# A change to a kernel

A Trainium2 kernel in Tile. Each change is traced through the code before it is run; then its result is given, and at the end why.

## The inputs

From the reference program:

~~~python
D_MODEL = 1024
BATCH = 1
SEQ = 512
DEPTH = 1
GRID_W = 64
CTX_LEN = 256
D_CONV = 1024
CONV_WIDTH = 31
N_HEADS = 8
QK_NOPE = 128
QK_ROPE = 64
V_DIM = 128
Q_LORA = 384
KV_LORA = 256
ROPE_THETA = 10000.0
Q_BLOCK = 128
ATTN_SCALE = (QK_NOPE + QK_ROPE) ** -0.5
D_FF = ((8 * D_MODEL // 3 + 255) // 256) * 256
EPS = 1e-6
_OFF_Q = 2 * D_CONV
_OFF_KV = _OFF_Q + Q_LORA
_OFF_KR = _OFF_KV + KV_LORA
_OFF_GATE = _OFF_KR + QK_ROPE
D_IN = _OFF_GATE + 2 * D_MODEL
kernel_name = "hybrid_conformer_mla_dit_block"
_first_inputs = setup_inputs
_narrow_inputs = setup_inputs
~~~

The reference program's inputs, by name, type and shape:

~~~text
x: float32 [1, 512, 1024]
c: float32 [1, 1024]
ctx: float32 [1, 256, 1024]
c_ctx: float32 [1024]
w_mod: float32 [1, 1024, 6144]
b_mod: float32 [1, 6144]
g_mix: float32 [1, 1024]
g_ffn: float32 [1, 1024]
w_in: float32 [1, 1024, 4800]
g_q: float32 [1, 384]
g_kv: float32 [1, 256]
w_uq: float32 [1, 384, 1536]
w_ukv: float32 [1, 256, 2048]
w_o_mla: float32 [1, 1024, 1024]
w_dw: float32 [1, 31, 1024]
b_dw: float32 [1, 1024]
ln_g: float32 [1, 1024]
ln_b: float32 [1, 1024]
w_pw: float32 [1, 1024, 1024]
w_out: float32 [1, 1024, 1024]
w_13: float32 [1, 1024, 5632]
w_2: float32 [1, 2816, 1024]
g_final: float32 [1024]
~~~

## The kernel

This version passes the check below. Parts that the changes do not touch are left out, as marked.

~~~python
import itertools
from contextlib import ExitStack, contextmanager
import numpy as np
import concourse.bass as bass
import concourse.tile as tile
from concourse import mybir
from concourse._compat import with_exitstack
F32 = mybir.dt.float32
F32R = mybir.dt.float32r
AF = mybir.ActivationFunctionType
ALU = mybir.AluOpType
AX = mybir.AxisListType
ET = mybir.EngineType
PSUM = bass.MemoryType.PSUM
P = 128
D = 1024
KD = D // P
S = 512
C = 256
H = 8
TAPS = 31
PAD = TAPS // 2
FF = 2816
KF = FF // P
EPS = 1e-6
WB = 512
NB0 = 2
NB1 = 7
W_BUFS = 6
MODS = (3, 3, 3)
MCOLS = (2, 4, 7)
UPAD = 544
UW = 520
HW = 258
WARM = (34,)
EARLY = 3
SCALE = (128 + 64) ** -0.5
VEC = {}
_off = 0
for _n, _w in (("cs", 16), ("b_mod", 48), ("g_mix", 8), ("g_ffn", 8), ("g_q", 3), ("g_kv", 2),
               ("b_dw", 8), ("ln_g", 8), ("ln_b", 8), ("g_final", 8)):
    VEC[_n] = (_off, _off + _w)
    _off += _w
NVEC = _off
@with_exitstack
def block_kernel(ctx: ExitStack, tc: tile.TileContext, I, out):
    nc = tc.nc
    pe, act, dve, pool, sp = nc.tensor, nc.scalar, nc.vector, nc.gpsimd, nc.sync
    cp = ctx.enter_context(tc.tile_pool(name="cp", bufs=1))
    wp = ctx.enter_context(tc.tile_pool(name="wp", bufs=3))
    ap = ctx.enter_context(tc.tile_pool(name="ap", bufs=58))
    tp = ctx.enter_context(tc.tile_pool(name="tp", bufs=3))
    sm = ctx.enter_context(tc.tile_pool(name="sm", bufs=4))
    bp = ctx.enter_context(tc.tile_pool(name="bp", bufs=4))
    pp = ctx.enter_context(tc.tile_pool(name="pp", bufs=1, space=PSUM))
    dp = ctx.enter_context(tc.tile_pool(name="dp", bufs=1, space=bass.MemoryType.DRAM))
    spill = [dp.tile([P, S], F32, name=f"spill{i}") for i in range(EARLY)]
    gate_ws = [None] * EARLY
    count = [0]
    def nm(s):
        count[0] += 1
        return f"{s}{count[0]}"
    @contextmanager
    def later(offset):
        tc.cur_priority += offset
        yield
        tc.cur_priority -= offset
    def slot(dt=F32, n=512):
        return ap.tile([P, n], dt, tag="act", name=nm("a"))
    def temp(n=512, dt=F32):
        return tp.tile([P, n], dt, tag="tmp", name=nm("t"))
    def small(n, tag="sm"):
        return sm.tile([P, n], F32, tag=f"{tag}{n}", name=nm("s"))
    def pair():
        return (bp.tile([P, 512], F32R, tag="ph", name=nm("ph"), bufs=3),
                bp.tile([P, 512], F32R, tag="pl", name=nm("pl"), bufs=3))
    def split_scaled(src, hi, lo):
        act.activation(hi, src, AF.Copy, scale=SCALE)
        dve.scalar_tensor_tensor(out=lo, in0=src, scalar=SCALE, in1=hi.bitcast(F32), op0=ALU.mult, op1=ALU.subtract)
    def split(src, hi, lo):
        act.copy(hi, src)
        dve.tensor_tensor(out=lo, in0=src, in1=hi.bitcast(F32), op=ALU.subtract)
    def load_w(src, n=1024):
        raw = wp.tile([P, n], F32, tag="wr", name=nm("wr"))
        sp.dma_start(out=raw, in_=src)
        return raw
    def w_slots(n):
        return tuple([wp.tile([P, WB], F32R, tag=t, name=nm(t), bufs=W_BUFS)[:, 0:min(WB, n - a)] for a in range(0, n, WB)]
                     for t in ("wh", "wl"))
    def wc(tiles, o, n=P):
        return tiles[o // WB][:, o % WB:o % WB + n]
    def w_hi(w, raw):
        for i, h in enumerate(w[0]):
            act.copy(h, raw[:, i * WB:i * WB + h.shape[-1]])
    def w_lo(w, raw, eng=None):
        for i, (h, l) in enumerate(zip(*w)):
            (eng or dve).tensor_tensor(out=l, in0=raw[:, i * WB:i * WB + h.shape[-1]], in1=h.bitcast(F32), op=ALU.subtract)
    def split_w(raw, n=1024, eng=None):
        w = w_slots(n)
        w_hi(w, raw)
        w_lo(w, raw, eng)
        return w
    def wtile(src, n=1024):
        return split_w(load_w(src, n), n)
    def mm3(ps, wh, wl, ah, al, first, last):
        pe.matmul(ps, lhsT=wh, rhs=ah, start=first, stop=False)
        pe.matmul(ps, lhsT=wh, rhs=al, start=False, stop=False)
        pe.matmul(ps, lhsT=wl, rhs=ah, start=False, stop=last)
    def gemm(ps, w, acts, sl=slice(None)):
        wh, wl = w
        n = len(acts)
        for k, (ah, al) in enumerate(acts):
            mm3(ps, wc(wh, k * P), wc(wl, k * P), ah[:, sl], al[:, sl], k == 0, k == n - 1)
    vec = cp.tile([P, NVEC], F32, name="vec")
    sp.dma_start(out=vec, in_=I["vec"])
    cst = cp.tile([P, 1152], F32, name="cst")
    ident, cos_t, sin_t = cst[:, 0:128], cst[:, 128:640], cst[:, 640:1152]
    stackr = cp.tile([P, 512], F32R, name="stackr")
    def v(name, i=None, n=1):
        a, b = VEC[name]
        return vec[:, a:b] if i is None else vec[:, a + i:a + i + n]
    ones = cp.tile([P, P], F32, name="ones")
    dve.memset(ones, 1.0)
    mhalf = cp.tile([P, 4], F32, name="mhalf")
    dve.memset(mhalf, -0.5)
    sc = cp.tile([P, 16], F32, name="sc")
    act.activation(sc, vec[:, 0:16], AF.Silu)
    bm1 = cp.tile([P, 16], F32, name="bm1")
    dve.tensor_scalar(out=bm1[:, 0:8], in0=v("b_mod", 8, 8), scalar1=1.0, scalar2=None, op0=ALU.add)
    dve.tensor_scalar(out=bm1[:, 8:16], in0=v("b_mod", 32, 8), scalar1=1.0, scalar2=None, op0=ALU.add)
    modc = cp.tile([P, 32], F32, name="modc")
    def rstd_cols(ps, n, nb):
        var = small(nb, "var")
        dve.tensor_scalar(out=var, in0=ps, scalar1=1.0 / n, scalar2=EPS, op0=ALU.mult, op1=ALU.add)
        r = small(nb, "rst")
        pool.tensor_tensor(out=r, in0=var, in1=mhalf[:, 0:nb], op=ALU.pow)
        return r
    def spread(r, nb, psp):
        dg = temp(nb * P)
        dve.tensor_tensor(
            out=dg.rearrange("p (b j) -> p b j", b=nb),
            in0=ident.unsqueeze(1).to_broadcast([P, nb, P]),
            in1=r.unsqueeze(2).to_broadcast([P, nb, P]), op=ALU.mult)
        bc = psp(nb * P)
        pe.matmul(bc, lhsT=ones, rhs=dg, start=True, stop=True)
        return bc
    def colsum(ps, sq, nb, first, last):
        for b in range(nb):
            pe.matmul(ps[:, b:b + 1], lhsT=sq[:, b * P:(b + 1) * P], rhs=ones[:, 0:1],
                      start=first and b == 0, stop=last and b == nb - 1)
    def ps_x(n=512):
        return pp.tile([P, 512], F32, tag="x", name=nm("px"), bufs=4)[:, 0:n]
    def ps_s():
        return pp.tile([P, 1024], F32, tag="s", name=nm("ps"), bufs=2)
    hx = [(slot(F32R), slot(F32R)) for _ in range(KD)]
    def wide():
        return bp.tile([P, 768], F32, tag="p", name=nm("p"))
    def mod_steps(c, after, acc):
        acc += [slot(), slot()]
        for kc in range(8):
            for e in range(2):
                md = wide()[:, 0:512]
                dve.tensor_copy(out=md[:, 0:1], in_=after[:, 0:1])
                sp.dma_start(out=md, in_=I["w_mod25"][c, kc, :, e * 512:e * 512 + 512])
                if kc:
                    dve.scalar_tensor_tensor(out=acc[e], in0=md, scalar=sc[:, 2 * kc:2 * kc + 1], in1=acc[e], op0=ALU.mult, op1=ALU.add)
                else:
                    dve.tensor_scalar(out=acc[e], in0=md, scalar1=sc[:, 2 * kc:2 * kc + 1], scalar2=None, op0=ALU.mult)
                yield
    def mod_chunk(c, after):
        acc = []
        pump(mod_steps(c, after, acc), 99)
        return acc
    def mod_cols(c, acc):
        ps = ps_x(8)
        for i in range(8):
            pe.matmul(ps[:, i:i + 1], lhsT=acc[i // 4][:, (i % 4) * P:(i % 4 + 1) * P], rhs=ones[:, 0:1], start=True, stop=True)
        col = modc[:, c * 8:c * 8 + 8]
        dve.tensor_tensor(out=col, in0=ps, in1=bm1[:, 8:16] if c == 2 else v("b_mod", 16 + c * 8, 8), op=ALU.add)
        if c == 0:
            dve.tensor_scalar(out=col, in0=col, scalar1=0.5, scalar2=None, op0=ALU.mult)
        elif c == 2:
            dve.tensor_tensor(out=col, in0=col, in1=v("g_ffn", 0, 8), op=ALU.mult)
    xs, mods, wq, hcs = [], [], [], []
    def md_tile():
        return bp.tile([P, 2 * UW], F32, tag="ur", name=nm("md"), bufs=4)[:, 0:D]
    def row_tile(j):
        t = bp.tile([P, 2 * UPAD], F32, tag="u", name=nm("row"), bufs=2)[:, 0:D]
        sp.dma_start(out=t, in_=I["crow"][:, j * D:j * D + D])
        return t
    def load_md(k):
        t = md_tile()
        sp.dma_start(out=t, in_=I["w_mod1"][k])
        return t
    def load_mod(k):
        t = [slot() for _ in range(2)]
        for j in range(2):
            sp.dma_start(out=t[j], in_=I["w_mod0"][k, :, 512 * j:512 * j + 512])
        mods.append((t, load_md(k)))
        t = wide()[:, 0:384]
        sp.dma_start(out=t, in_=I["w_kv"][k])
        wq.append(t)
    ab = ps_s()
    accx = [ab[:, 0:512], ab[:, 512:1024], ps_x()]
    tiny = ps_x
    def row_dot(md, row, col):
        dve.scalar_tensor_tensor(out=md, in0=md, scalar=1.0, in1=row, op0=ALU.mult, op1=ALU.mult, accum_out=col)
    mod_s = cp.tile([P, 32], F32, name="mod_s")
    def shift_dots(k):
        ps = tiny(2)
        for kc in range(8):
            pe.matmul(ps, lhsT=mods[k][0][kc // 4][:, (kc % 4) * P:(kc % 4 + 1) * P], rhs=sc[:, 2 * kc:2 * kc + 2],
                      start=kc == 0, stop=kc == 7)
        act.copy(mod_s[:, 2 * k:2 * k + 2], ps)
    def scale_dot(k):
        row_dot(mods[k][1], crow, mod_s[:, 16 + k:17 + k])
    def warm(n):
        ps = tiny(P)
        for _ in range(n):
            pe.matmul(ps, lhsT=ones, rhs=ones, start=True, stop=True)
    def shift_scale(k):
        ss = small(2, "ss")
        act.activation(ss[:, 0:1], mod_s[:, 2 * k:2 * k + 1], AF.Identity, bias=v("b_mod", k))
        dve.tensor_scalar(out=ss[:, 1:2], in0=mod_s[:, 16 + k:17 + k], scalar1=bm1[:, k:k + 1], scalar2=v("g_mix", k),
                          op0=ALU.add, op1=ALU.mult)
        return ss
    def pump(it, n):
        for _ in range(n):
            if next(it, it) is it:
                break
    kva, qa, kvac, cw = [], [], [], []
    conv, o_t = [None] * KD, [None] * H
    def mm_steps(ps, w, acts):
        wh, wl = w
        n = len(acts)
        for k, (ah, al) in enumerate(acts):
            a_, b_ = wc(wh, k * P), wc(wl, k * P)
            for i, (l, r) in enumerate(((a_, ah), (a_, al), (b_, ah))):
                pe.matmul(ps, lhsT=l, rhs=r, start=k == 0 and i == 0, stop=k == n - 1 and i == 2)
                yield
    def conv_steps(i, wg=None, wa=None):
        u = bp.tile([P, 2, UPAD], F32R, tag="u", name=nm("u"), bufs=2)
        yield u
        ps = ps_x()
        yield from mm_steps(ps, wg() if wg else wtile(I["w_in"][3 + KD + i]), hx)
        sg = temp()
        act.activation(sg, ps, AF.Tanh, scale=0.5)
        ps = ps_x()
        yield from mm_steps(ps, wa() if wa else wtile(I["w_in"][3 + i]), hx)
        pool.memset(u[:, :, 0:PAD].bitcast(F32), 0.0)
        pool.memset(u[:, :, PAD + S:].bitcast(F32), 0.0)
        dve.scalar_tensor_tensor(out=sg, in0=sg, scalar=1.0, in1=ps, op0=ALU.add, op1=ALU.mult)
        split(sg, u[:, 0, PAD:PAD + S], u[:, 1, PAD:PAD + S])
    def tap_rows(u, g):
        ur = bp.tile([P, 2, UW], F32R, tag="ur", name=nm("ur"), bufs=4)
        for s_ in range(4):
            pool.dma_start(out=ur[32 * s_:32 * s_ + 32].bitcast(F32), in_=u[32 * g:32 * g + 32, :, 8 * s_:8 * s_ + UW].bitcast(F32))
        return ur
    def tap_group(w, ur, g, parts):
        ps = ps_s()
        for q in range(2):
            dst = ps[:, q * 512:q * 512 + HW]
            for m in range(2):
                o = (2 * g + m) * P
                x = 4 * m + HW * q
                mm3(dst, wc(w[0], o), wc(w[1], o), ur[:, 0, x:x + HW], ur[:, 1, x:x + HW], m == 0, m == 1)
        e = bp.tile([P, 2 * HW], F32, tag="e", name=nm("e"), bufs=3)
        act.activation(e.rearrange("p (q n) -> p q n", q=2), ps.rearrange("p (q n) -> p q n", q=2)[:, :, 0:HW], AF.Copy, scale=0.5)
        for j in range(4):
            pool.dma_start(out=parts[j][32 * g:32 * g + 32, :], in_=e[32 * j:32 * j + 32, j:j + S])
    def tap_sum(i, parts):
        a = parts[0]
        conv[i] = a
        dve.scalar_tensor_tensor(out=a, in0=parts[1], scalar=v("b_dw", i), in1=a, op0=ALU.add, op1=ALU.add)
        for t in parts[2:]:
            dve.tensor_tensor(out=a, in0=a, in1=t, op=ALU.add)
    def evac(ps, n=512):
        h, l = slot(F32R), slot(F32R)
        split(ps, h, l)
        return h, l
    vt = {}
    def prep_v(wh, wl, g):
        tiles = []
        for j in range(3):
            ps = ps_x()
            for b in range(2):
                tb = 2 * j + b
                for k in range(2):
                    ah, al = kva[k] if tb < 4 else kvac[k]
                    o = (tb if tb < 4 else tb - 4) * P
                    dst = ps[:, b * 256:(b + 1) * 256]
                    rh, rl = wc(wh, k * 256, 256), wc(wl, k * 256, 256)
                    pe.matmul(dst, lhsT=ah[:, o:o + P], rhs=rh, start=k == 0, stop=False)
                    pe.matmul(dst, lhsT=ah[:, o:o + P], rhs=rl, start=False, stop=False)
                    pe.matmul(dst, lhsT=al[:, o:o + P], rhs=rh, start=False, stop=k == 1)
            tiles.append(evac(ps))
        vt[g] = tiles
    kt = {}
    def prep_kx(wh, wl, base):
        ps = ps_x()
        for k in range(2):
            o = base + k * P
            mm3(ps, wc(wh, o), wc(wl, o), kva[k][0], kva[k][1], k == 0, k == 1)
        return evac(ps)
    def prep_kc(wh, wl, base, h, kx):
        ps = ps_x(C)
        for k in range(2):
            o = base + k * P
            mm3(ps, wc(wh, o), wc(wl, o), kvac[k][0], kvac[k][1], k == 0, k == 1)
        kc = slot(F32R)
        split(ps, kc[:, 0:C], kc[:, C:2 * C])
        kt[h] = (kx, (kc[:, 0:C], kc[:, C:2 * C]))
    qn, qs = {}, {}
    def prep_qn(wh, wl, h):
        ps = ps_x()
        for k in range(3):
            mm3(ps, wc(wh, k * P), wc(wl, k * P), qa[k][0], qa[k][1], k == 0, k == 2)
        qn[h] = slot(F32R), slot(F32R)
        split_scaled(ps, *qn[h])
    def prep_qr(wh, wl):
        ps = ps_x()
        for k in range(3):
            o = 384 + k * P
            mm3(ps, wc(wh, o), wc(wl, o), qa[k][0], qa[k][1], k == 0, k == 2)
        return rope_split(rope_ts(ps))
    def rope_ts(ps):
        ts = []
        for tab in (cos_t, sin_t):
            t = temp()
            dve.tensor_tensor(out=t, in0=ps, in1=tab, op=ALU.mult)
            ts.append(t)
        return ts
    def rope_split(ts):
        o = []
        for t in ts:
            o.append(pair())
            split(t, *o[-1])
        return o
    def rope_sum(ps, terms, e):
        for i, hl in enumerate(terms):
            o = (2 * e + i) * P
            for j, x in enumerate(hl):
                pe.matmul(ps, lhsT=stackr[:, o:o + P], rhs=x, start=i + j == 0, stop=i + j == 2)
    def stack_q(h, terms):
        ps = ps_x()
        rope_sum(ps, terms, h % 2)
        t = slot(F32R)
        act.activation(t, ps, AF.Copy, scale=SCALE)
        dve.scalar_tensor_tensor(out=t[64:128, :], in0=ps[64:128, :], scalar=SCALE, in1=t[64:128, :].bitcast(F32),
                                 op0=ALU.mult, op1=ALU.subtract)
        qs[h] = t
    def prep(h):
        o = h % 2 * D
        n = 640 if o else D
        w = wtile(I["w_uq"][h // 2, :, o:o + n], n)
        if o:
            prep_qn(*w, h)
            kx = prep_kx(*w, n - 256)
            prep_kc(*w, n - 256, h, kx)
            return
        terms = prep_qr(*w)
        prep_qn(*w, h)
        kx = prep_kx(*w, n - 256)
        prep_kc(*w, n - 256, h, kx)
        stack_q(h, terms)
        prep_v(*wtile(I["w_uv"][h // 2], 512), h // 2)
        stack_q(h + 1, terms)
    def scores(h, qb):
        qh, ql = qn[h]
        (kxh, kxl), (kch, kcl) = kt[h]
        s = ps_s()
        q0 = qb * P
        for i, (l, rx_, rc_) in enumerate((
                (qh, kxh, kch), (qh, kxl, kcl), (ql, kxh, kch),
                (qs[h], krh, krc[:, 0:C]), (qs[h], krl, krc[:, C:2 * C]))):
            pe.matmul(s[:, 0:512], lhsT=l[:, q0:q0 + P], rhs=rx_, start=i == 0, stop=i == 4)
            pe.matmul(s[:, 512:768], lhsT=l[:, q0:q0 + P], rhs=rc_, start=i == 0, stop=i == 4)
        nmx = small(1, "nmx")
        dve.reduce_max(nmx, s[:, 0:768], axis=AX.X, negate=True)
        p = wide()
        den = small(1, "den")
        act.activation(p, s[:, 0:768], AF.Exp, bias=nmx, accum_out=den)
        r = small(1, "r")
        dve.reciprocal(r, den)
        act.activation(p, p, AF.Copy, scale=r)
        return p
    def attend(h, ps_, urs):
        g, e = h // 2, h % 2
        po = ps_x()
        w = wtile(I["w_dwx"][h])
        parts = [slot() for _ in range(4)]
        for kb in range(6):
            pt = ps_x()
            for qb in range(4):
                pe.transpose(pt[:, qb * P:(qb + 1) * P], ps_[qb][:, kb * P:(kb + 1) * P], ident)
            ph, pl = pair()
            split(pt, ph, pl)
            vh, vl = vt[g][kb // 2]
            o = (kb % 2) * 256 + e * P
            mm3(po, vh[:, o:o + P], vl[:, o:o + P], ph, pl, kb == 0, kb == 5)
            if 1 <= kb <= 4:
                tap_group(w, urs[kb - 1], kb - 1, parts)
        a = slot()
        act.copy(a, po)
        o_t[h] = a
        return parts
    def gate_steps(i):
        ps = ps_x()
        yield from mm_steps(ps, gate_ws[i], hx)
        t = slot()
        act.activation(t, ps, AF.Tanh, scale=0.5)
        pool.dma_start(out=spill[i], in_=t)
    def gate_w(i, after=None):
        raw = wp.tile([P, D], F32, tag="wr", name=nm("wr"))
        if after is not None:
            act.copy(raw[:, 0:1], after[:, 0:1])
        sp.dma_start(out=raw, in_=I["w_in"][i])
        return split_w(raw)
    def gate(i, after=None, w=None):
        w = w or gate_w(i, after)
        ps = ps_x()
        gemm(ps, w, hx)
        t = slot()
        act.activation(t, ps, AF.Tanh, scale=0.5)
        return t
    sg_mla = [None] * KD
    def gate_mla(i, after=None, w=None):
        sg_mla[i] = gate(19 + KD + i, after, w)
    with tc.manual_schedule(engines={ET.PE, ET.DVE, ET.Activation, ET.Pool, ET.SP}):
        for k in range(KD):
            t = slot()
            sp.dma_start(out=t, in_=I["xT"][:, k, :])
            xs.append(t)
        crow = row_tile(0)
        sp.dma_start(out=ident, in_=I["cst"][:, 0:128])
        for k in range(4):
            load_mod(k)
        ssq = slot()
        for k in range(KD):
            sq = ssq if k == 0 else temp()
            act.activation(sq, xs[k], AF.Square)
            if k:
                dve.tensor_tensor(out=ssq, in0=ssq, in1=sq, op=ALU.add)
        act.activation(crow, crow, AF.Silu)
        warm(WARM[0])
        st = tiny(4)
# ... lines 447 to 455 left out
        for k in range(KD):
# ... lines 457 to 459 left out
            if k == 4:
                WS = [(I["w_qa"][j], D) for j in range(3)] + [(I["w_in"][3 + o], D) for o in (KD, 0, KD + 1, 1)]
                WS += [(I["w_in"][19 + KD - EARLY + i], D) for i in range(EARLY)] + [(I["w_in"][1], D), (I["w_in"][2], D)]
                WS += [(I["w_uq"][0, :, 0:D], D), (I["w_in"][0], D), (I["w_uv"][0], 512)]
                raws, ws, loaded = [load_w(*w_) for w_ in WS[:3]], [], [3]
                sp.dma_start(out=cst[:, 128:1152], in_=I["cst"][:, 128:1152])
                ccrow = row_tile(1)
                mats = slot()
                sp.dma_start(out=mats, in_=I["cst"][:, 1152:1664])
                cs = [slot() for _ in range(4)]
                for j in range(4):
                    sp.dma_start(out=cs[j], in_=I["ctxT"][:, j, :])
                ctxs = [cs[i // 2][:, (i % 2) * C:(i % 2) * C + C] for i in range(KD)]
            hh, hl = hx[k]
            t = temp()
            dve.scalar_tensor_tensor(out=t, in0=xs[k], scalar=ss[:, 1:2], in1=rx if k else bc, op0=ALU.mult, op1=ALU.mult)
            act.activation(hh, t, AF.Identity, bias=ss[:, 0:1])
            if k == 0:
# ... lines 478 to 498 left out
            if k == KD - 1:
                ws.append(split_w(raws.pop(0)))
                raws.append(load_w(*WS[3]))
                loaded[0] = 4
        def squares(srcs, n):
            o = []
            for p_ in srcs:
                sq = slot(n=n)
                act.activation(sq, p_, AF.Square)
                o.append(sq)
            return o
        def added(o):
            for sq in o[1:]:
                dve.tensor_tensor(out=o[0], in0=o[0], in1=sq, op=ALU.add)
            return o[0]
        def diag(r, n):
            dg = slot(n=n)
            dve.tensor_tensor(
                out=dg.rearrange("p (b j) -> p b j", b=n // P),
                in0=ident.unsqueeze(1).to_broadcast([P, n // P, P]),
                in1=r.unsqueeze(2).to_broadcast([P, n // P, P]), op=ALU.mult)
            return dg
        def bcast(dg, n):
            bc = tiny(n)
            pe.matmul(bc, lhsT=ones, rhs=dg, start=True, stop=True)
            o = slot(n=n)
            act.copy(o, bc)
            return o
        def latent_t(srcs, g, bc, dst, n):
            ts = []
            for i, s_ in enumerate(srcs):
                t = slot(n=n)
                dve.scalar_tensor_tensor(out=t, in0=s_, scalar=v(g, i), in1=bc, op0=ALU.mult, op1=ALU.mult)
                act.copy(dst[i][0], t)
                ts.append(t)
            return ts
        def latent_lo(ts, dst):
            for i, t in enumerate(ts):
                dve.tensor_tensor(out=dst[i][1], in0=t, in1=dst[i][0].bitcast(F32), op=ALU.subtract)
# ... lines 538 to 542 left out
        for _ in range(2):
            h_ = slot(F32R)
            kvac.append((h_[:, 0:C], h_[:, C:2 * C]))
        def fill():
            for j in range(3):
                yield from mm_steps(accq[j], ws[j], hx)
            for i in range(2):
                it = conv_steps(i, lambda: ws[3 + 2 * i], lambda: ws[4 + 2 * i])
                us.append(next(it))
                yield from it
            for i in range(EARLY):
                gate_ws[i] = ws[7 + i]
                yield from gate_steps(i)
        def nxt_w(n=1):
            for _ in range(n):
                ws.append(split_w(raws.pop(0), WS[len(ws)][1]))
                if loaded[0] < len(WS):
                    raws.append(load_w(*WS[loaded[0]]))
                    loaded[0] += 1
        def dot():
            k = len(done)
            done.append(k)
            row_dot(mds[k], ccrow, mod_s[:, 24 + k:25 + k])
            if k + 4 < KD:
                mds.append(load_md(k + 4))
        done, us = [], []
        F = fill()
# ... lines 570 to 573 left out
        kq = added(squares(accx[0:2], S))
        pump(F, 9)
        colsum(st_kv, kq, 4, True, True)
        r_kv = rstd_cols(st_kv, 256, 4)
# ... lines 578 to 580 left out
        dg_kv = diag(r_kv, S)
        pump(F, 14)
        bc_kv = bcast(dg_kv, S)
        act.copy(stackr, mats)
        pump(F, 9)
        qq = squares(accq[0:1], S)
        rope_sum(accx[2], tk, 0)
# ... lines 588 to 591 left out
        dve.tensor_tensor(out=krl, in0=accx[2], in1=krh.bitcast(F32), op=ALU.subtract)
        pump(F, 18)
        qq += squares(accq[1:2], S)
        dve.tensor_tensor(out=qq[0], in0=qq[0], in1=qq[1], op=ALU.add)
# ... lines 596 to 598 left out
        dot()
        pump(F, 23)
        qq += squares(accq[2:3], S)
        q2 = slot()
# ... lines 603 to 605 left out
        dot()
        pump(F, 6)
        for i, sq in enumerate(cq):
            colsum(st_c, sq, 2, i == 0, i == KD - 1)
        r_c = rstd_cols(st_c, D, 2)
        dg_c = diag(r_c, C)
        pump(F, 4)
        colsum(st_q, qq[0], 4, True, True)
        r_q = rstd_cols(st_q, 384, 4)
        dot()
        dg_q = diag(r_q, S)
        pump(F, 14)
        bc_q = bcast(dg_q, S)
        tq = latent_t([accq[0], accq[1], q2], "g_q", bc_q, qa, S)
        nxt_w()
        latent_lo(tq, qa)
        dot()
        pump(F, 10)
        rc = bcast(dg_c, C)
        dot()
# ... lines 626 to 628 left out
        dot()
        pump(F, 14)
        ssc = cp.tile([P, 16], F32, name="ssc")
        dve.tensor_tensor(out=ssc[:, 0:8], in0=mod_s[:, 0:16].rearrange("p (k e) -> p k e", e=2)[:, :, 1], in1=v("b_mod", 0, 8), op=ALU.add)
        dve.tensor_tensor(out=ssc[:, 8:16], in0=mod_s[:, 24:32], in1=bm1[:, 0:8], op=ALU.add)
        dve.tensor_tensor(out=ssc[:, 8:16], in0=ssc[:, 8:16], in1=v("g_mix", 0, 8), op=ALU.mult)
        nxt_w()
        pump(F, 24)
        ts = []
        for k in range(KD + 1):
            if k < KD:
                t = temp(C)
                dve.scalar_tensor_tensor(out=t, in0=ctxs[k], scalar=ssc[:, 8 + k:9 + k], in1=rc, op0=ALU.mult, op1=ALU.mult)
                hc = slot(F32R)
                hcs.append((hc[:, 0:C], hc[:, C:2 * C]))
                act.activation(hcs[k][0], t, AF.Identity, bias=ssc[:, k:k + 1])
                ts.append(t)
            if k:
                dve.scalar_tensor_tensor(out=hcs[k - 1][1], in0=ts[k - 1], scalar=ssc[:, k - 1:k], in1=hcs[k - 1][0].bitcast(F32),
# ... lines 648 to 650 left out
            if k:
                pump(F, 6)
        nxt_w()
        pump(F, 12)
        nxt_w()
        pump(F, 12)
        pkv = ps_x()
        gemm(pkv[:, 0:C], ws[10], hcs)
        pump(F, 12)
        gemm(pkv[:, C:2 * C], ws[11], hcs)
        kq = squares([pkv[:, 0:C], pkv[:, C:2 * C]], C)
        nxt_w()
        wu = ws[12]
        kq = added(kq)
        pump(F, 99)
        colsum(st_c2, kq, 2, True, True)
        r_c2 = rstd_cols(st_c2, 256, 2)
        terms = prep_qr(*wu)
        dg_c = diag(r_c2, C)
        nxt_w()
        prep_qn(*wu, 0)
        bc_c = bcast(dg_c, C)
        pkr = ps_x(C)
        gemm(pkr, ws[13], hcs)
        latent_lo(latent_t([pkv[:, 0:C], pkv[:, C:2 * C]], "g_kv", bc_c, kvac, C), kvac)
        nxt_w()
        split(pkr, krc[:, 0:C], krc[:, C:2 * C])
        stack_q(0, terms)
        kx = prep_kx(*wu, 768)
        stack_q(1, terms)
        prep_kc(*wu, 768, 0, kx)
        prep_v(*ws[14], 0)
    parts = None
    for h in range(H):
        urs = [tap_rows(us[h], g) for g in range(4)]
        pr = [scores(h, qb) for qb in range(2)]
        if h < 6:
            it = conv_steps(h + 2)
            us.append(next(it))
            pump(it, 24)
        pr += [scores(h, qb) for qb in range(2, 4)]
        if h < 6:
            pump(it, 99)
        if parts:
            tap_sum(h - 1, parts)
        if h + 1 < H:
            prep(h + 1)
        if h == 6:
            gate_mla(0, o_t[4])
        if h == 7:
            gate_mla(1, o_t[5])
            gate_mla(2, o_t[5])
        parts = attend(h, pr, urs)
    tap_sum(7, parts)
    for i in range(3, KD):
        gate_mla(i, o_t[6])
    if True:
        maccs = [[], [], []]
        mods_it = itertools.chain(*(mod_steps(i, o_t[7], maccs[i]) for i in range(3)))
        tot = slot()
        for i in range(1, KD):
            dve.tensor_tensor(out=tot, in0=conv[0] if i == 1 else tot, in1=conv[i], op=ALU.add)
        sg_conv = [gate(19 + i, o_t[6]) for i in range(2)]
        mean = ps_x()
        pe.matmul(mean, lhsT=ones, rhs=tot, start=True, stop=True)
        ssq = slot()
        for i in range(KD):
            dve.scalar_tensor_tensor(out=conv[i], in0=mean, scalar=-1.0 / D, in1=conv[i], op0=ALU.mult, op1=ALU.add)
            sq = temp() if i else ssq
            act.activation(sq, conv[i], AF.Square)
            if i:
                dve.tensor_tensor(out=ssq, in0=ssq, in1=sq, op=ALU.add)
        for i in range(2, 7 - EARLY):
            sg_conv.append(gate(19 + i, o_t[6]))
            pump(mods_it, MODS[0])
        st = ps_x(4)
        colsum(st, ssq, 4, True, True)
        sg_conv.append(gate(19 + 7 - EARLY, o_t[6]))
        for i in range(EARLY):
            t = slot()
            act.copy(t[:, 0:1], o_t[6][:, 0:1])
            sp.dma_start(out=t, in_=spill[i])
            sg_conv.append(t)
        oa = []
        for h in range(H):
            a, b = slot(F32R), slot(F32R)
            split(o_t[h], a, b)
            oa.append((a, b))
        bc = spread(rstd_cols(st, D, 4), 4, ps_x)
        yc = []
        for i in range(KD):
            dve.tensor_tensor(out=conv[i], in0=conv[i], in1=bc, op=ALU.mult)
            t = temp()
            act.activation(t, conv[i], AF.Silu, bias=v("ln_b", i), scale=v("ln_g", i))
            a, b = slot(F32R), slot(F32R)
            split(t, a, b)
            yc.append((a, b))
        m1 = []
        for i in range(KD):
            w = wtile(I["w_o"][i])
            ps = ps_x()
            gemm(ps, w, oa)
            dve.scalar_tensor_tensor(out=sg_mla[i], in0=sg_mla[i], scalar=1.0, in1=ps, op0=ALU.add, op1=ALU.mult)
            m1.append(sg_mla[i])
            pump(mods_it, MODS[1])
        mg = []
        for i in range(KD):
            w = wtile(I["w_pw"][i])
            ps = ps_x()
            gemm(ps, w, yc)
            t = sg_conv[i]
            dve.scalar_tensor_tensor(out=t, in0=t, scalar=1.0, in1=ps, op0=ALU.add, op1=ALU.mult)
            dve.tensor_tensor(out=t, in0=t, in1=m1[i], op=ALU.add)
            a, b = slot(F32R), slot(F32R)
            split(t, a, b)
            mg.append((a, b))
            pump(mods_it, MODS[2])
            if i in MCOLS:
                mod_cols(MCOLS.index(i), maccs[MCOLS.index(i)])
        HALF = (slice(0, 256), slice(256, 512))
# ... lines 771 to 773 left out
        def out_tile(i, ps, sl, hf):
            dve.scalar_tensor_tensor(out=x2[i][:, sl], in0=ps, scalar=modc[:, i:i + 1], in1=x2[i][:, sl], op0=ALU.mult, op1=ALU.add)
            for q in hf:
                sq = temp(256)
                act.activation(sq, x2[i][:, HALF[q]], AF.Square)
                if i == 0:
                    dve.tensor_copy(out=ssqs[q], in_=sq)
                else:
                    dve.tensor_tensor(out=ssqs[q], in0=ssqs[q], in1=sq, op=ALU.add)
        for i in range(KD):
            t = slot() if i < 5 else bp.tile([P, 2 * UW], F32, tag="ur", name=nm("x2"), bufs=4)[:, 0:S]
            act.copy(t[:, 0:1], m1[0][:, 0:1])
            sp.dma_start(out=t, in_=I["xT"][:, i, :])
            x2.append(t)
        for i in range(5):
            ps = ps_x()
            gemm(ps, wtile(I["w_out"][i]), mg)
            out_tile(i, ps, slice(0, 512), (0, 1))
        wo = {i: wtile(I["w_out"][i]) for i in (5, 6, 7)}
        hx2 = [(slot(F32R), slot(F32R)) for _ in range(KD)]
        gt = []
        def glu(pa, pb):
            a = temp()
            act.activation(a, pa, AF.Silu)
            t = temp()
            dve.tensor_tensor(out=t, in0=pb, in1=a, op=ALU.mult)
            h, l = pair() if len(gt) >= KF - 3 else (slot(F32R), slot(F32R))
            split(t, h, l)
            gt.append((h, l))
        def half(i, q, hooks={}):
            ps = ps_x(256)
            wh, wl = wo[i]
            for k in range(KD):
                if k in hooks:
                    hooks[k]()
                mm3(ps, wc(wh, k * P), wc(wl, k * P), mg[k][0][:, HALF[q]], mg[k][1][:, HALF[q]], k == 0, k == KD - 1)
            return ps
        def half_out(i, q, ps):
            sl = HALF[q]
            dve.scalar_tensor_tensor(out=x2[i][:, sl], in0=ps, scalar=modc[:, i:i + 1], in1=x2[i][:, sl], op0=ALU.mult, op1=ALU.add)
            sq = temp(256)
            act.activation(sq, x2[i][:, sl], AF.Square)
            if i < 7:
                dve.tensor_tensor(out=ssqs[q], in0=ssqs[q], in1=sq, op=ALU.add)
            return sq
        st, bcs, dgs, sq7 = [None, None], [None, None], [None, None], [None, None]
        def n_part(q):
            st[q] = ps_x(2)
            colsum(st[q], ssqs[q], 2, True, False)
        def n_sum(q):
            colsum(st[q], sq7[q], 2, False, True)
        def n_diag(q, r):
            dgs[q] = temp(256)
            dve.tensor_tensor(
                out=dgs[q].rearrange("p (b j) -> p b j", b=2),
                in0=ident.unsqueeze(1).to_broadcast([P, 2, P]),
                in1=r.unsqueeze(2).to_broadcast([P, 2, P]), op=ALU.mult)
        def n_bcast(q):
            bcs[q] = ps_x(256)
            pe.matmul(bcs[q], lhsT=ones, rhs=dgs[q], start=True, stop=True)
        pend = []
        def n_lo():
            if pend:
                q, k, t = pend.pop()
                hh, hl = hx2[k]
                dve.scalar_tensor_tensor(out=hl[:, HALF[q]], in0=t, scalar=modc[:, 8 + k:9 + k], in1=hh[:, HALF[q]].bitcast(F32),
                                         op0=ALU.add, op1=ALU.subtract)
        def n_hx(q, *ks):
            sl = HALF[q]
            for k in ks:
                t = temp(256)
                dve.scalar_tensor_tensor(out=t, in0=x2[k][:, sl], scalar=modc[:, 16 + k:17 + k], in1=bcs[q], op0=ALU.mult, op1=ALU.mult)
                act.activation(hx2[k][0][:, sl], t, AF.Identity, bias=modc[:, 8 + k:9 + k])
                n_lo()
                pend.append((q, k, t))
        def mm_half(ps, w, k, q):
            mm3(ps[:, HALF[q]], wc(w[0], k * P), wc(w[1], k * P), hx2[k][0][:, HALF[q]], hx2[k][1][:, HALF[q]], k == 0, k == KD - 1)
# ... lines 851 to 912 left out
        PARTS = ((0, 8), (8, 16), (16, 22))
        def ff_tile(i, ps, sl, hf):
            dve.scalar_tensor_tensor(out=x2[i][:, sl], in0=ps, scalar=modc[:, 24 + i:25 + i], in1=x2[i][:, sl], op0=ALU.mult, op1=ALU.add)
            for q in hf:
                sq = temp(256)
                act.activation(sq, x2[i][:, HALF[q]], AF.Square)
                if i == 0:
                    dve.tensor_copy(out=ssqs[q], in_=sq)
                else:
                    dve.tensor_tensor(out=ssqs[q], in0=ssqs[q], in1=sq, op=ALU.add)
        def w_2(i):
            return [wtile(I["w_2"][i, :, a * P:b * P], (b - a) * P) for a, b in PARTS]
        def w2_gemm(ps, ws, sl, hooks={}):
            for (a, b), (wh, wl) in zip(PARTS, ws):
                for k in range(a, b):
                    if k in hooks:
                        hooks[k]()
                    o = (k - a) * P
                    mm3(ps, wc(wh, o), wc(wl, o), gt[k][0][:, sl], gt[k][1][:, sl], k == 0, k == KF - 1)
# ... lines 932 to 936 left out
        i = KD - 1
        st, dg, xg = [None, None], [None, None], [slot() for _ in range(KD)]
        def f_part(q):
            st[q] = ps_x(2)
            colsum(st[q], ssqs[q], 2, True, False)
        def f_sum(q, sq):
            colsum(st[q], sq, 2, False, True)
            r = rstd_cols(st[q], D, 2)
            dg[q] = temp(256)
            dve.tensor_tensor(
                out=dg[q].rearrange("p (b j) -> p b j", b=2),
                in0=ident.unsqueeze(1).to_broadcast([P, 2, P]),
                in1=r.unsqueeze(2).to_broadcast([P, 2, P]), op=ALU.mult)
        def f_out(q):
            sl = HALF[q]
            bc = ps_x(256)
            pe.matmul(bc, lhsT=ones, rhs=dg[q], start=True, stop=True)
            for k in range(0, KD, 2):
                t = slot()
                for e in range(2):
                    dve.tensor_tensor(out=t[:, HALF[e]], in0=xg[k + e][:, sl], in1=bc, op=ALU.mult)
                if k < KD - 2:
                    sp.dma_start(out=out[k:k + 2, :, sl].rearrange("k p s -> p k s"), in_=t.rearrange("p (k s) -> p k s", k=2))
                else:
                    for e in range(2):
                        sp.dma_start(out=out[k + e, :, sl], in_=t[:, HALF[e]])
        def f_tile(ps, q):
            sl = HALF[q]
            dve.scalar_tensor_tensor(out=x2[i][:, sl], in0=ps, scalar=modc[:, 24 + i:25 + i], in1=x2[i][:, sl], op0=ALU.mult, op1=ALU.add)
            sq = temp(256)
            act.activation(sq, x2[i][:, sl], AF.Square)
            act.activation(xg[i][:, sl], x2[i][:, sl], AF.Copy, scale=v("g_final", i))
            return sq
        with tc.manual_schedule(engines={ET.PE, ET.DVE, ET.Activation, ET.Pool}):
# ... lines 971 to 973 left out
            for k in range(KD - 1):
                act.activation(xg[k], x2[k], AF.Copy, scale=v("g_final", k))
            ps = ps_x(256)
            w2_gemm(ps, ws, HALF[1], {1: lambda: f_part(0), 4: lambda: f_sum(0, sq), 11: lambda: f_out(0), 18: lambda: f_part(1)})
            f_sum(1, f_tile(ps, 1))
            f_out(1)
def _rope_consts():
    f32 = np.float32
    t = np.arange(S)
    inv = (f32(10000.0) ** (-np.arange(0, 32, 2, dtype=f32) / f32(32))).astype(f32)
    tab = np.zeros((P, 1664), f32)
    for r in range(P):
        pos = (t // 64 if r % 64 < 32 else t % 64).astype(f32)
        ang = (pos * inv[r % 16]).astype(f32)
        tab[r, 128:640] = np.cos(ang)
        tab[r, 640:1152] = np.sin(ang) if r % 32 < 16 else -np.sin(ang)
    tab[:, 0:128] = np.eye(P, dtype=f32)
    i = np.arange(P)
    for e in range(2):
        src = 64 * e + i % 64
        for j, row in enumerate((src, src ^ 16)):
            tab[row, 1152 + (2 * e + j) * P + i] = 1.0
    return tab
def _cols(a):
    a = np.asarray(a).reshape(-1, P)
    return a.T
def _tiles(w):
    k, n = w.shape
    return np.ascontiguousarray(w.reshape(k // P, P, n // P, P).transpose(2, 1, 0, 3)).reshape(n // P, P, k)
def _layout(i):
    i = {n: np.asarray(a) for n, a in i.items()}
    w_in = i["w_in"][0]
    a, g, q, kv, kr, gc, gm = np.split(w_in, [1024, 2048, 2432, 2688, 2752, 3776], axis=1)
    w_kv = np.concatenate([kv, kr, kr], axis=1)
    uq = i["w_uq"][0].reshape(3, P, 4, 2, 192)
    ukv = i["w_ukv"][0].reshape(2, P, H, 2, P)
    qn = uq[..., :P].transpose(3, 2, 1, 0, 4).reshape(2, 4, P, 384)
    qr = uq[..., P:].transpose(2, 1, 0, 3, 4).reshape(4, P, 384)
    uk = ukv[:, :, :, 0].transpose(2, 1, 0, 3).reshape(4, 2, P, 256)
    mod = i["w_mod"][0].reshape(KD, P, 6, KD, P)
    o = {
        "xT": i["x"][0].T.reshape(KD, P, S).transpose(1, 0, 2),
        "ctxT": i["ctx"][0].T.reshape(4, 2, P, C).transpose(2, 0, 1, 3).reshape(P, 4, 2 * C),
        "cst": _rope_consts(),
        "vec": np.concatenate([
            np.stack([_cols(i["c"]), _cols(i["c_ctx"])], axis=2).reshape(P, 16), _cols(i["b_mod"]), _cols(i["g_mix"]), _cols(i["g_ffn"]),
            _cols(i["g_q"]), _cols(i["g_kv"]), _cols(i["b_dw"]), _cols(i["ln_g"]), _cols(i["ln_b"]),
            _cols(i["g_final"])], axis=1),
        "w_dwx": _tap_blocks(i["w_dw"][0]),
        "w_mod0": mod[:, :, 0].transpose(2, 1, 0, 3).reshape(KD, P, D),
        "w_mod1": i["w_mod"][0][:, D:2 * D].T.reshape(KD, P, D),
        "crow": np.broadcast_to(np.concatenate([i["c"].reshape(D), i["c_ctx"].reshape(D)]), (P, 2 * D)),
        "w_mod25": mod[:, :, 2:6].transpose(2, 0, 1, 3, 4).reshape(4, KD, P, D),
        "w_kv": w_kv.reshape(KD, P, 384), "w_qa": _tiles(q),
        "w_in": _tiles(np.concatenate([kr, kr, kv, a, g, gc, gm], axis=1)),
        "w_uq": np.concatenate([qn[0], qr, uk[:, 0], qn[1], uk[:, 1]], axis=2),
        "w_uv": ukv[:, :, :, 1].reshape(2, P, 4, 256).transpose(2, 1, 0, 3).reshape(4, P, 512),
        "w_o": _tiles(i["w_o_mla"][0]),
        "w_pw": _tiles(i["w_pw"][0]),
        "w_out": _tiles(i["w_out"][0]),
        "w_13": _tiles(i["w_13"][0]),
        "w_2": _tiles(i["w_2"][0]),
    }
    return {n: np.ascontiguousarray(x) for n, x in o.items()}
def _tap_blocks(w):
    pad = np.zeros((32, D), np.float32)
    pad[:TAPS] = w
    pad = pad.reshape(4, 2, 4, KD, 4, 32)
    o = np.zeros((KD, 4, 32, 4, 2, 4, 32), np.float32)
    for c in range(32):
        o[:, :, c, :, :, :, c] = pad[..., c].transpose(3, 0, 4, 1, 2)
    return o.reshape(KD, P, D)
SHAPES = {
    "xT": (P, KD, S), "ctxT": (P, 4, 2 * C), "cst": (P, 1664), "vec": (P, NVEC),
    "w_dwx": (KD, P, D), "w_mod0": (KD, P, D), "w_mod1": (KD, P, D), "crow": (P, 2 * D), "w_mod25": (4, KD, P, D), "w_kv": (KD, P, 384), "w_qa": (3, P, D), "w_in": (35, P, D),
    "w_uq": (4, P, 1664), "w_uv": (4, P, 512), "w_o": (KD, P, D), "w_pw": (KD, P, D), "w_out": (KD, P, D),
    "w_13": (2 * KF, P, D), "w_2": (KD, P, FF),
}
def program():
    import concourse.bacc as bacc
    nc = bacc.Bacc("TRN2", target_bir_lowering=False, num_devices=1, dynamic_dma_scratch_size=2048)
    ins = {n: nc.dram_tensor(f"in_{n}_dram", s, F32, kind="ExternalInput").ap() for n, s in SHAPES.items()}
    out = nc.dram_tensor("out_0_dram", (KD, P, S), F32, kind="ExternalOutput").ap()
    with tile.TileContext(nc) as tc:
        block_kernel(tc, ins, out)
    return nc
def kernel(**inputs):
    from concourse.bass_utils import run_bass_kernel_spmd
    arrays = {f"in_{n}_dram": a for n, a in _layout(inputs).items()}
    r = run_bass_kernel_spmd(program(), [arrays], core_ids=[0])
    got = r.results[0]["out_0_dram"]
    return np.ascontiguousarray(got.reshape(D, S).T).reshape(1, S, D)
~~~

## The check

Each version is built for the chip and then run in the instruction-level simulator with its race detector on. The run must end, and the outputs must be finite and agree with the reference within bounds. A version can fail by a data race, a semaphore race, a deadlock, NaN or inf, wrong values, a read of memory that it has not written, or a refusal by the build. The simulator fills memory that was never written with NaN and refuses most reads of bytes that still belong to an earlier tile. Tile gives a tile its slot at its first write; tiles of one tag take their slots in the order in which the code first writes them, while other ready work may be reordered; a deadlock over slots is found when the kernel is built.

## Change 1, to the kernel above

~~~diff
--- before.py
+++ after.py
@@ -34,6 +34,9 @@
 HW = 258
 WARM = (34,)
 EARLY = 3
+DV = (0, 2, 5)
+STAPS, PTAPS, KTAPS = 1, 2, 1
+GATES = {4: (0,), 6: (1,), 7: (2, 3)}
 SCALE = (128 + 64) ** -0.5
 VEC = {}
 _off = 0
@@ -48,7 +51,7 @@
     pe, act, dve, pool, sp = nc.tensor, nc.scalar, nc.vector, nc.gpsimd, nc.sync
     cp = ctx.enter_context(tc.tile_pool(name="cp", bufs=1))
     wp = ctx.enter_context(tc.tile_pool(name="wp", bufs=3))
-    ap = ctx.enter_context(tc.tile_pool(name="ap", bufs=58))
+    ap = ctx.enter_context(tc.tile_pool(name="ap", bufs=57))
     tp = ctx.enter_context(tc.tile_pool(name="tp", bufs=3))
     sm = ctx.enter_context(tc.tile_pool(name="sm", bufs=4))
     bp = ctx.enter_context(tc.tile_pool(name="bp", bufs=4))
@@ -112,7 +115,9 @@
         for k, (ah, al) in enumerate(acts):
             mm3(ps, wc(wh, k * P), wc(wl, k * P), ah[:, sl], al[:, sl], k == 0, k == n - 1)
     vec = cp.tile([P, NVEC], F32, name="vec")
+    wd = cp.tile([P, len(DV), 32], F32, name="wd")
     sp.dma_start(out=vec, in_=I["vec"])
+    sp.dma_start(out=wd, in_=I["w_dwc"])
     cst = cp.tile([P, 1152], F32, name="cst")
     ident, cos_t, sin_t = cst[:, 0:128], cst[:, 128:640], cst[:, 640:1152]
     stackr = cp.tile([P, 512], F32R, name="stackr")
@@ -184,8 +189,10 @@
     xs, mods, wq, hcs = [], [], [], []
     def md_tile():
         return bp.tile([P, 2 * UW], F32, tag="ur", name=nm("md"), bufs=4)[:, 0:D]
+    def pads(tag):
+        return bp.tile([P, 2, UPAD], F32R, tag=tag, name=nm(tag), bufs=1)
     def row_tile(j):
-        t = bp.tile([P, 2 * UPAD], F32, tag="u", name=nm("row"), bufs=2)[:, 0:D]
+        t = pads(("u", "y")[j]).bitcast(F32).rearrange("p a b -> p (a b)")[:, 0:D]
         sp.dma_start(out=t, in_=I["crow"][:, j * D:j * D + D])
         return t
     def load_md(k):
@@ -239,7 +246,7 @@
                 pe.matmul(ps, lhsT=l, rhs=r, start=k == 0 and i == 0, stop=k == n - 1 and i == 2)
                 yield
     def conv_steps(i, wg=None, wa=None):
-        u = bp.tile([P, 2, UPAD], F32R, tag="u", name=nm("u"), bufs=2)
+        u = None if i in DV else pads("u")
         yield u
         ps = ps_x()
         yield from mm_steps(ps, wg() if wg else wtile(I["w_in"][3 + KD + i]), hx)
@@ -247,10 +254,37 @@
         act.activation(sg, ps, AF.Tanh, scale=0.5)
         ps = ps_x()
         yield from mm_steps(ps, wa() if wa else wtile(I["w_in"][3 + i]), hx)
+        if i in DV:
+            if not ys:
+                ys.append(pads("y").bitcast(F32))
+            u = ys[0][:, DV.index(i) % 2]
+            if DV.index(i) < 2:
+                pool.memset(u[:, 0:PAD], 0.0)
+                pool.memset(u[:, PAD + S:], 0.0)
+            dve.scalar_tensor_tensor(out=sg, in0=sg, scalar=1.0, in1=ps, op0=ALU.add, op1=ALU.mult)
+            act.activation(u[:, PAD:PAD + S], sg, AF.Copy, scale=0.5)
+            line.append(dve_taps(i, u))
+            return
         pool.memset(u[:, :, 0:PAD].bitcast(F32), 0.0)
         pool.memset(u[:, :, PAD + S:].bitcast(F32), 0.0)
         dve.scalar_tensor_tensor(out=sg, in0=sg, scalar=1.0, in1=ps, op0=ALU.add, op1=ALU.mult)
         split(sg, u[:, 0, PAD:PAD + S], u[:, 1, PAD:PAD + S])
+    ys, line = [], []
+    def dve_taps(i, u):
+        n = DV.index(i)
+        a = slot()
+        conv[i] = a
+        for t in range(TAPS):
+            w = wd[:, n, t:t + 1]
+            if t == 0:
+                dve.tensor_scalar(out=a, in0=u[:, 0:S], scalar1=w, scalar2=v("b_dw", i), op0=ALU.mult, op1=ALU.add)
+            else:
+                dve.scalar_tensor_tensor(out=a, in0=u[:, t:t + S], scalar=w, in1=a, op0=ALU.mult, op1=ALU.add)
+            yield
+    def taps(n):
+        for _ in range(n):
+            while line and next(line[0], line) is line:
+                line.pop(0)
     def tap_rows(u, g):
         ur = bp.tile([P, 2, UW], F32R, tag="ur", name=nm("ur"), bufs=4)
         for s_ in range(4):
@@ -384,11 +418,12 @@
         dve.reciprocal(r, den)
         act.activation(p, p, AF.Copy, scale=r)
         return p
-    def attend(h, ps_, urs):
+    def attend(h, ps_, i, urs):
         g, e = h // 2, h % 2
         po = ps_x()
-        w = wtile(I["w_dwx"][h])
-        parts = [slot() for _ in range(4)]
+        if urs:
+            w = wtile(I["w_dwx"][i])
+            parts = [slot() for _ in range(4)]
         for kb in range(6):
             pt = ps_x()
             for qb in range(4):
@@ -398,12 +433,13 @@
             vh, vl = vt[g][kb // 2]
             o = (kb % 2) * 256 + e * P
             mm3(po, vh[:, o:o + P], vl[:, o:o + P], ph, pl, kb == 0, kb == 5)
-            if 1 <= kb <= 4:
+            if urs and 1 <= kb <= 4:
                 tap_group(w, urs[kb - 1], kb - 1, parts)
+            taps(KTAPS)
         a = slot()
         act.copy(a, po)
         o_t[h] = a
-        return parts
+        return (i, parts) if urs else None
     def gate_steps(i):
         ps = ps_x()
         yield from mm_steps(ps, gate_ws[i], hx)
@@ -680,29 +716,33 @@
         stack_q(1, terms)
         prep_kc(*wu, 768, 0, kx)
         prep_v(*ws[14], 0)
-    parts = None
+    parts, wait = None, None
+    cur = (1, us[1])
     for h in range(H):
-        urs = [tap_rows(us[h], g) for g in range(4)]
-        pr = [scores(h, qb) for qb in range(2)]
-        if h < 6:
-            it = conv_steps(h + 2)
-            us.append(next(it))
-            pump(it, 24)
-        pr += [scores(h, qb) for qb in range(2, 4)]
-        if h < 6:
-            pump(it, 99)
+        i, u = cur or (None, None)
+        urs = [tap_rows(u, g) for g in range(4)] if cur else None
+        pr = []
+        it = conv_steps(h + 2) if h < 6 else iter(())
+        u = next(it, None)
+        cur = (h + 2, u) if h < 6 and h + 2 not in DV else None
+        for qb in range(4):
+            pr.append(scores(h, qb))
+            taps(STAPS)
+            if qb == 1:
+                pump(it, 24)
+        pump(it, 99)
         if parts:
-            tap_sum(h - 1, parts)
+            tap_sum(*parts)
         if h + 1 < H:
             prep(h + 1)
-        if h == 6:
-            gate_mla(0, o_t[4])
-        if h == 7:
-            gate_mla(1, o_t[5])
-            gate_mla(2, o_t[5])
-        parts = attend(h, pr, urs)
-    tap_sum(7, parts)
-    for i in range(3, KD):
+            taps(PTAPS)
+        for j in GATES.get(h, ()):
+            gate_mla(j, o_t[max(h - 2, 0)] if h > 1 else None)
+        parts = attend(h, pr, i, urs)
+    if parts:
+        tap_sum(*parts)
+    taps(99)
+    for i in range(sum(len(g) for g in GATES.values()), KD):
         gate_mla(i, o_t[6])
     if True:
         maccs = [[], [], []]
@@ -1020,6 +1060,7 @@
             _cols(i["g_q"]), _cols(i["g_kv"]), _cols(i["b_dw"]), _cols(i["ln_g"]), _cols(i["ln_b"]),
             _cols(i["g_final"])], axis=1),
         "w_dwx": _tap_blocks(i["w_dw"][0]),
+        "w_dwc": np.pad(i["w_dw"][0].reshape(TAPS, KD, P)[:, list(DV)].transpose(2, 1, 0), ((0, 0), (0, 0), (0, 1))),
         "w_mod0": mod[:, :, 0].transpose(2, 1, 0, 3).reshape(KD, P, D),
         "w_mod1": i["w_mod"][0][:, D:2 * D].T.reshape(KD, P, D),
         "crow": np.broadcast_to(np.concatenate([i["c"].reshape(D), i["c_ctx"].reshape(D)]), (P, 2 * D)),
@@ -1045,7 +1086,7 @@
     return o.reshape(KD, P, D)
 SHAPES = {
     "xT": (P, KD, S), "ctxT": (P, 4, 2 * C), "cst": (P, 1664), "vec": (P, NVEC),
-    "w_dwx": (KD, P, D), "w_mod0": (KD, P, D), "w_mod1": (KD, P, D), "crow": (P, 2 * D), "w_mod25": (4, KD, P, D), "w_kv": (KD, P, 384), "w_qa": (3, P, D), "w_in": (35, P, D),
+    "w_dwx": (KD, P, D), "w_dwc": (P, len(DV), 32), "w_mod0": (KD, P, D), "w_mod1": (KD, P, D), "crow": (P, 2 * D), "w_mod25": (4, KD, P, D), "w_kv": (KD, P, 384), "w_qa": (3, P, D), "w_in": (35, P, D),
     "w_uq": (4, P, 1664), "w_uv": (4, P, 512), "w_o": (KD, P, D), "w_pw": (KD, P, D), "w_out": (KD, P, D),
     "w_13": (2 * KF, P, D), "w_2": (KD, P, FF),
 }
~~~

### Trace

1. Hunks in order.
- New constants `DV`, tap counts, `GATES`.
- `ap` bufs 58 → 57 (tag "act").
- `wd` [128,3,32] in `cp`, loaded by `sp`.
- `pads`: tags "u" and "y", one buffer each. `crow` takes "u", `ccrow` takes "y".
- `conv_steps`: DV channels write a half of one "y" tile and queue `dve_taps`.
- `dve_taps`, `taps`: 31 DVE ops into one "act" slot.
- `attend`: `w` and `parts` only if `urs`; `taps(KTAPS)` per kb.
- Head loop: `cur`, tap pumping, gate 0 moved to h=4.
- Host: `w_dwc` and its shape.

2. Values. Tap t reads `u[:, t:t + S]`; t=30 ends at column 542 of 544. The PE path uses offset 8s+4m+j into the same padding, so the tap index agrees. The 0.5 moves to `act.activation(u[:, PAD:PAD + S], sg, AF.Copy, scale=0.5)`, and `b_dw` enters at t=0. `w_dwc` goes (31,3,128) → (128,3,31) → padded to 32, matching `SHAPES`.

3. Operands. The taps are DVE ops on SBUF from partition 0 with fp32 pointer scalars. `pool.memset` targets SBUF. The `sp` DMA in `row_tile` sees `.bitcast(F32)` on the destination, so source and destination dtypes are equal and no cast is asked of HWDGE.

4. Coverage. The PE path handles channel 1 at h=0, 3 at h=2, 4 at h=3, 6 at h=5, 7 at h=6. DV covers 0, 2, 5, so all eight `conv[i]` get written. With one "u" buffer, u4's first write waits for the `tap_rows(u3)` DMAs, whose "ur" slots were freed by `attend(0)`. That chain has no cycle.

5. Tap count. Each head gives 4+2+6 = 12 steps. An exhausted generator is popped within the same step, so channel 0 takes steps 1–31, channel 2 steps 32–62, channel 5 steps 63–93. Is half 0 overwritten early? Channel 5 writes it at h=3, after 40 steps, past 31. The borders come from the memsets under `DV.index(i) < 2` and stay zero, since only `PAD:PAD + S` is rewritten. Step 63 falls in h=5 (steps 61–72), at qb=2: `conv[5]` takes its slot before `prep(6)`.

6. "y" handover in the manual section. `ys[0]` needs `ccrow` released, meaning the last `dot()`. Channel 0's tail runs at step 72+48+1 = 121 of `F`. Printed pumps before the last `dot()` sum to 9+14+9+18+23+6+4+14+10 = 107, and the following `pump(F, 14)` reaches 121, after that `dot()`. Lines 626–628 and other gaps are left out and could hold more pumps; the printed lines show no cycle.

7. Long-lived "act" tiles during attention. Printed: `hx` 16, `kvac` 2. The allocation of `kva` (4), `qa` (6), `krh`, `krl`, `krc` (3) is left out. Could they live outside "act"? Passing version per partition, in bytes: ap 118784; wp 12288+24576; tp 6144; bp ph/pl 12288, p 12288, ur 16640, u 8704, e 6192; cp about 8200. The sum is about 226100, against 229376 − 2048 = 227328. No further 2 KiB tile fits, and the other tags cycle each head. The base is therefore 31. All 31 are read after h=5: by `prep(7)`, `scores(7)` and the gates. The new version frees 2048 and adds 384 bytes, so space is no issue.

8. Passing version at h=5. Held: base 31, `vt[2]` 6 (read by `attend(5)`), `o_t[0..4]` 5, `conv[0..4]` 5, giving 47. `prep(6)` adds qn 2, kx 2, kc 1, qs 1, v 6, qs 1 = 13, giving 60. That exceeds 58 in a passing kernel and needs resolving. `prep(6)` takes nine "x" tiles: qr, qn, kx, kc, stack, v0, v1, v2, stack. `po` is the tenth and the first `pt` the eleventh. With `bufs=4`, `pt` needs only that at most three others are live: `po`, v2 and the last stack. Those two may wait unevacuated, holding back 3 slots. The need is 47+10 = 57 ≤ 58. The transposes then run and `vt[2]` frees two slots after kb=1. The count agrees with the constant, with one slot spare.

9. New version at the same point. Base 31, `vt[2]` 6, `o_t[0..4]` 5. Convs: 0 and 2 (DVE), 1, 3, 4 (`tap_sum`, one slot each), and 5 (step 5) make 6. `GATES[4] = (0,)` adds `sg_mla[0]`, written at h=4 and first read in the `w_o` loop. Total 49. Both new tiles precede `prep(6)` in code order, so they take their slots first. Of 57, 8 remain: qn 2, kx 2, kc 1, qs 1, v0 2. The evacuation of v1, `h, l = slot(F32R), slot(F32R)` in `evac`, finds none. The need is 59.

10. Can anything free a slot? The four "x" banks hold v1, v2, the last stack, and `po`'s turn. `pt = ps_x()` gets no bank while `po` precedes it in the tag, or even if it did, `po` and `pt` need two banks and one is free. Without `pt` there is no `mm3(po, vh…)`, so `vt[2]` stays. `scores(6)` would free qn, kt and qs, but its four "p" buffers are held by `pr` of h=5 until those transposes, and at most two "s" tiles exist for four query blocks. `parts` come after the blocked tiles in tag order. `conv`, `o_t`, `sg_mla[0]` are last read after the loop, behind more `slot()` calls. The cycle: v1's evacuation waits on an "act" slot, the slot on `vt[2]`'s readers, the readers on `pt`, and `pt` on v1's bank.

11. Earlier heads. At h=3: 31 + 6 + `o_t` 3 + convs 0,1,2,3 (4) + 10 = 54 ≤ 57. At h=4: 31 + `vt[2]` 6 + `o_t` 4 + convs 5 + qs[5] 1 + `prep(5)` 5 + gate 1 = 53. Neither blocks, so h=5 is the first shortfall.

12. Later phases. The feed-forward section also loses a slot, but its lines 851–912 are left out and it comes after step 10. `f_out` is partly left out and untouched by the diff.

13. Weighing. Values, bounds, operands and tile reuse close in steps 2–5. The "y" handover shows no cycle in the printed lines, and a hidden one would also be a deadlock. The shortfall at h=5 is two slots on every schedule, because first writes of a tag follow code order. It rests on the base of 31, which step 7 supports by space and step 8 by the near-exact fit with 58. The forecast is a slot deadlock found when the kernel is built.

Verdict before the run: it deadlocks (chance of passing: 14 in 100).

### Result

The version deadlocked.

~~~text
DeadlockException: Deadlock detected!
Tile a848_3673 (needed by I-3675, InstTensorCopy from kernel.py::84) is waiting for a slot of tag 'act' of pool 'ap' (bufs=57); all of that tag's slots are held by a10_106, a11_107, a12_108, a133_560, a134_561, a135_562, a136_563, a137_564, a138_565, a139_566, a13_109, a140_567, a141_568, a142_569, a143_570, a144_571, a145_572, a146_573, a147_574, a14_110, a15_111, a16_112, a1_97, a2_98, a338_1429, a386_1625, a3_99, a416_1783, a4_100, a506_2167, a564_2405, a576_2453, a595_2564, a5_101, a659_2837, a660_2838, a662_2854, a663_2855, a665_2871, a666_2872, a675_2896, a6_102, a705_3054, a759_3300, a7 [cut]
Tile px868_3732 (needed by I-3733, InstMatmult from kernel.py::430) is waiting for a slot of tag 'x' of pool 'pp' (bufs=4); all of that tag's slots are held by px847_3660, px850_3677, px853_3694, px855_3704.
Tile e887_3853 (needed by I-3854, InstActivation from kernel.py::302) is waiting for a slot of tag 'e' of pool 'bp' (bufs=3); all of that tag's slots are held by e872_3757, e877_3789, e882_3821.
Tile ps901_3915 (needed by I-3916, InstMatmult from kernel.py::410) is waiting for a slot of tag 's' of pool 'pp' (bufs=2); all of that tag's slots are held by ps886_3840, ps896_3895.
Tile p898_3908 (needed by I-3910, InstActivation from kernel.py::416) is waiting for a slot of tag 'p' of pool 'bp' (bufs=4); all of that tag's slots are held by p787_3417, p792_3437, p803_3492, p809_3513.
If the tiles on a line above must be live at the same time, raise bufs= for their tag or give some of them another tag.
  line 1104, in kernel: r = run_bass_kernel_spmd(program(), [arrays], core_ids=[0])
  line 1098, in program: with tile.TileContext(nc) as tc:
~~~

## Trying a fix

Steps 9 and 10 already found this. a848 is v1's first half in `prep_v`; all 57 `act` slots are held. px847, px850, px853 and px855 are v1, v2, the last stack and `po`, so px868, the first `pt`, gets no bank. The holder list is cut.

~~~diff
--- before.py
+++ after.py
@@ -52,5 +52,5 @@
     cp = ctx.enter_context(tc.tile_pool(name="cp", bufs=1))
     wp = ctx.enter_context(tc.tile_pool(name="wp", bufs=3))
-    ap = ctx.enter_context(tc.tile_pool(name="ap", bufs=57))
+    ap = ctx.enter_context(tc.tile_pool(name="ap", bufs=58))
     tp = ctx.enter_context(tc.tile_pool(name="tp", bufs=3))
     sm = ctx.enter_context(tc.tile_pool(name="sm", bufs=4))
@@ -59,4 +59,8 @@
     dp = ctx.enter_context(tc.tile_pool(name="dp", bufs=1, space=bass.MemoryType.DRAM))
     spill = [dp.tile([P, S], F32, name=f"spill{i}") for i in range(EARLY)]
+    cspill = [dp.tile([P, S], F32, name=f"cspill{i}") for i in range(3)]
+    def stash(i, t):
+        if i < len(cspill):
+            pool.dma_start(out=cspill[i], in_=t)
     gate_ws = [None] * EARLY
     count = [0]
@@ -282,4 +286,5 @@
                 dve.scalar_tensor_tensor(out=a, in0=u[:, t:t + S], scalar=w, in1=a, op0=ALU.mult, op1=ALU.add)
             yield
+        stash(i, a)
     def taps(n):
         for _ in range(n):
@@ -299,5 +304,5 @@
                 x = 4 * m + HW * q
                 mm3(dst, wc(w[0], o), wc(w[1], o), ur[:, 0, x:x + HW], ur[:, 1, x:x + HW], m == 0, m == 1)
-        e = bp.tile([P, 2 * HW], F32, tag="e", name=nm("e"), bufs=3)
+        e = bp.tile([P, 2 * HW], F32, tag="e", name=nm("e"), bufs=2)
         act.activation(e.rearrange("p (q n) -> p q n", q=2), ps.rearrange("p (q n) -> p q n", q=2)[:, :, 0:HW], AF.Copy, scale=0.5)
         for j in range(4):
@@ -309,4 +314,5 @@
         for t in parts[2:]:
             dve.tensor_tensor(out=a, in0=a, in1=t, op=ALU.add)
+        stash(i, a)
     def evac(ps, n=512):
         h, l = slot(F32R), slot(F32R)
@@ -743,4 +749,7 @@
         tap_sum(*parts)
     taps(99)
+    for i in range(len(cspill)):
+        conv[i] = slot()
+        sp.dma_start(out=conv[i], in_=cspill[i])
     for i in range(sum(len(g) for g in GATES.values()), KD):
         gate_mla(i, o_t[6])
~~~

Parking `conv[0]` to `conv[2]` in DRAM cuts the need at h=5 from 59 to 56; with `vt[2]` gone and `parts` added it is 57 of 58. Restoring 58 keeps the feed-forward allowance of the passing version. One `e` buffer pays for that slot and `wd`. With two `e` buffers both `s` banks may wait for `parts`, which the count allows. The risks are the left-out allocations and the three reloads, ordered after the loop's tiles. Chance of passing: 80 in 100.

The patched version passed the check.

The run confirms that the patched version builds and agrees with the reference; it was not run on a chip. The patch cures the fault and keeps the gate at h=4, at the price of one "e" buffer and DRAM round trips for three `conv` tiles. "px868, the first `pt`" is false: it is kb=1's. "pays for that slot and `wd`" is false: 2064 bytes do not cover 2048+384. No run tested a hunk alone.

## Why change 1 failed

A tile takes its slot at its first write, and a tag's tiles are first written in code order; this comes from the check's description. The kb=0 transposes still ran: no `vt[2]` pair frees before kb=1 is read, and that read needs the missing "x" slot. Before the change the same point needed 47+10 = 57 of 58, because neither `conv[5]` nor `sg_mla[0]` was held there.

The cycle is real and no program is built.

On a chip. The build stops while the instructions are being ordered, so no program exists and nothing reaches a chip.

The trace in hindsight. Step 9 decided it, naming the blocked evacuation and the need of 59.

Step 10 is false in "`pt = ps_x()` gets no bank while `po` precedes it in the tag": the kb=0 transposes write `pt` before `mm3` writes `po`, and the `pt` that waits is kb=1's. Step 8's "`po` is the tenth and the first `pt` the eleventh" is likewise reversed in write order. Step 5's "Each head gives 4+2+6 = 12" fails for h=7, which gives 10. Step 12's "`f_out` is partly left out" is false: its whole body is printed. Step 7's sum leaves out the tiles of pool `sm`, so "The sum is about 226100" is too low; the room is smaller still, and its conclusion that no further 2 KiB tile fits is not hurt.

Steps 6 and 7 rested on left-out lines. The holders `a133` to `a147` (15) beside the 16 `hx` tiles support the base of 31, the message lists no wait on "y", and the patched version ran to its end with the "y" handover unchanged.

To carry over. When a change lowers a pool's `bufs`, adds long-lived tiles or writes them earlier, recount the tag's live tiles at the fullest loop trip in first-write order. Include the PSUM tiles that stay held until an evacuation gets its SBUF slot, and check whether the readers that would free a slot need those same PSUM slots.
